# A change to a kernel

A Trainium2 kernel in raw Bass. Each change is traced through the code before it is run; then its result is given, and at the end why.

## The inputs

From the reference program:

~~~python
D_MODEL = 1024
BATCH = 1
SEQ = 256
DEPTH = 1
HEAD_DIM = 64
MIX_WIDTH = D_MODEL
ATT_HEADS = 8
GDN_HEADS = 8
ATT_WIDTH = ATT_HEADS * HEAD_DIM
GDN_WIDTH = GDN_HEADS * HEAD_DIM
MOBA_BLOCK = 256
MOBA_TOPK = 3
MOBA_QCHUNK = 32
GDN_CHUNK = 64
CONV_WIDTH = 4
D_FF = 4 * D_MODEL
REL_BUCKETS = 32
REL_MAX_EXACT = 16
REL_MAX_DIST = 128
EPS = 1e-6
IN_SIZES = [ATT_WIDTH, ATT_WIDTH, ATT_WIDTH, 3 * GDN_WIDTH, GDN_WIDTH, GDN_HEADS, GDN_HEADS]
IN_COLS = sum(IN_SIZES)
CONV_WIDTH_2 = D_MODEL
CONV_K = 3
RET_HEADS = 4
RET_QK_DIM = D_MODEL // RET_HEADS
RET_V_DIM = 2 * RET_QK_DIM
RET_QK = RET_HEADS * RET_QK_DIM
RET_V = RET_HEADS * RET_V_DIM
CHUNK = 128
ROPE_BASE = 10000.0
D_FF_2 = -(-8 * D_MODEL // (3 * 256)) * 256
IN_SIZES_2 = (CONV_WIDTH_2, CONV_WIDTH_2, CONV_WIDTH_2, RET_QK, RET_QK, RET_V, RET_V, D_MODEL, D_MODEL)
N_IN = sum(IN_SIZES_2)
_drawn_inputs = setup_inputs
def setup_inputs(seed=0):
    out = dict(first_inputs(seed))
    for name, value in second_inputs(seed + 1).items():
        if name != "x":
            out[name + "_2"] = value
    return out
def setup_inputs(seed=0):
    import zlib
    import numpy as np
    out = dict(_drawn_inputs(seed))
    spreads = {}
    factors = {'g_ret_2': 6.306, 'g_ffn_2': 3.732}
    for name, (base, spread) in spreads.items():
        noise = np.random.default_rng([zlib.crc32(name.encode()), seed]).standard_normal(out[name].shape)
        drawn = base * np.exp(spread * noise) if base else spread * noise
        out[name] = __import__('jax').numpy.asarray(drawn.astype(out[name].dtype))
    for name, factor in factors.items():
        out[name] = (out[name] * factor).astype(out[name].dtype)
    return out
~~~

## The kernel

This version passes the check below. Parts that the changes do not touch are left out, as marked.

~~~python
import math
from contextlib import ExitStack
import numpy as np
import concourse.bass as bass
from concourse import mybir
F32 = mybir.dt.float32
FR = mybir.dt.float32r
ALU = mybir.AluOpType
ACT = mybir.ActivationFunctionType
AXX = mybir.AxisListType.X
EPS = 1e-6
S = 256
# ... lines 13 to 24 left out
BASE = 8
# ... lines 26 to 31 left out
def table_gdn():
    i = np.arange(128)[:, None]
    j = np.arange(128)[None, :]
    same = i // BASE == j // BASE
    parts = [(i <= j).astype(np.float32), np.where(i == j, 1, NEG).astype(np.float32), np.ones((128, 128), np.float32),
             (same & (i < j)).astype(np.float32), same.astype(np.float32), (i % BASE == j).astype(np.float32),
# ... lines 38 to 123 left out
    def wait_ge(self, by, name):
        value = by.at[name] if self.strict else by.at.get(name, 1)
        if value and self.met.get(by, 0) < value:
            self.met[by] = value
            self.e.wait_ge(by.sem, value)
# ... lines 129 to 137 left out
def bc(a, n):
    return a.unsqueeze(2).broadcast_to([128, a.shape[1], n])
def rep(a, m):
    return a.unsqueeze(1).broadcast_to([128, m, a.shape[1]])
def cols(c):
    return slice(c * 512, c * 512 + 512)
# ... lines 144 to 151 left out
def place(k):
    c = k % 4 // 2 * 128
    return k // 4 * 2 + k % 2, slice(c, c + 128)
# ... lines 155 to 159 left out
def memory(nc, top):
    M = Memory()
    def sb(stack, name, shape, dt=F32):
        return stack.enter_context(nc.sbuf_tensor("t_" + name, shape, dt))
    M.banks = top.enter_context(nc.psum_tensor("banks", [128, 8, 512], F32))
    M.bank = [M.banks[:, i, :] for i in range(8)]
    M.raw = sb(top, "raw", [128, RR, U])
    M.wh = sb(top, "wh", [128, HR, U], FR)
    M.wl = sb(top, "wl", [128, HR, U], FR)
    M.hx = sb(top, "hx", [128, 8, 2, S], FR)
    M.hh, M.hl = M.hx[:, :, 0, :], M.hx[:, :, 1, :]
    M.x = sb(top, "x", [128, 2, D])
    M.xt = sb(top, "xt", [128, 2, D])
    M.ident = sb(top, "ident", [128, 128])
    M.small = sb(top, "small", [128, 256])
    st = M.st = sb(top, "st", [128, 128])
    M.half = sb(top, "half", [128, 128])
    hold = sb(top, "hold", [128, 2048])
    M.wbc = hold[:, 0:1024]
    M.rest = M.wbc.rearrange("p (i n) -> p i n", i=2)
    M.junk, M.junk2 = hold[:, 1024:1536], hold[:, 1536:2048]
    M.ms, M.mp, M.part, M.xpart = st[:, 0:2], st[:, 2:4], st[:, 4:8], st[:, 8:12]
    M.lg, M.sp = st[:, 16:24], st[:, 24:32]
    M.mv, M.rs = st[:, 40:44].rearrange("p (n w) -> p n w", w=2), st[:, 44:46]
    with ExitStack() as p1:
# ... lines 185 to 188 left out
        M.dU = sb(p1, "dU", [128, 16, 128])
        M.AT = hold[:].rearrange("p (s n) -> p s n", n=128)
        tab = M.tab = sb(p1, "tab", [128, 10, 128])
        gs = M.gs = sb(p1, "gs", [128, 256])
        M.rbc = sb(p1, "rbc", [128, S])[:]
        cin1 = cin[:].rearrange("p a b -> p (a b)")
        cout1 = cout[:].rearrange("p a s -> p (a s)")
        M.ng8 = kb[:, 0, 0:384]
        M.xT = cout1[:, 0:8 * S]
        M.X = cin1[:, 0:1024].rearrange("p (s n) -> p s n", s=16)
        M.sq = cin1[:, 0:2048]
        M.zz = cin1[:, 2048:3072].rearrange("p (t n) -> p t n", t=2)
        M.nearby = M.xt[:].rearrange("p t (s n) -> p (t s) n", n=128)
        M.XT = M.xt[:, 0, :].rearrange("p (s n) -> p s n", n=64)
        fold = tab[:, 7:10, :].rearrange("p a n -> p (a n)")
        M.levels = [fold[:, 64 * l:64 * l + 64] for l in range(len(LEVELS))]
        M.same64, M.eye64 = fold[:, 192:256], fold[:, 256:320]
        M.kd = tm[:, 0, 0:512]
        M.triu, M.unit_or_low, M.ones, M.near, M.same, delta, M.cap = (tab[:, i, :] for i in range(7))
        M.delta, M.ind = delta[:, 0:BASE], delta[:, 64:96]
        M.ab = M.dU[:, 0:2, :].rearrange("p a n -> p (a n)")
        M.sa, M.eb = (gs[:, i:i + 16].rearrange("p (c h) -> p c h", c=2) for i in (0, 16))
        M.sa1, M.eb1, M.sn = gs[:, 0:16], gs[:, 16:32], gs[:, 32:48]
        M.ea, M.beta, M.graw, M.gcum = gs[:, 48:56], gs[:, 56:72], gs[:, 72:88], gs[:, 88:104]
        M.fold = gs[:, 208:224]
        M.eg, M.kdx, M.rn, M.so = gs[:, 104:120], gs[:, 120:136], gs[:, 136:168], gs[:, 176:192]
        M.ab_ = M.ng8[:, 0:128].rearrange("p (s i) -> p s i", i=BASE)
        M.xc = M.ng8[:, 128:256].rearrange("p (s i) -> p s i", i=BASE)
        M.pr = M.ng8[:, 256:384].rearrange("p (s i) -> p s i", i=BASE)
        M.co = M.sq[:, 1024:2048]
        M.Ug = [heads(kb[:, g, :]) for g in range(2)]
        M.zt = tm[:, 0, 512:1024]
        M.vn, M.S1 = tm[:, 1, 0:512], tm[:, 1, 512:768]
        M.bk, M.nk = gs[:, 224:240], gs[:, 240:256]
        M.o_all = M.sq[:, 0:1024].rearrange("p (c n) -> p c n", c=2)
        M.qs, M.r1 = M.sq[:, 1024:1536], M.sq[:, 1536:2048]
        M.osq = kb[:].rearrange("p c n -> p (c n)")
# ... lines 226 to 242 left out
        M.up = sb(p2, "up", [128, 2, 512])
        M.tail = sb(p2, "tail", [128, 2, 512])
        M.rl = sb(p2, "rl", [128, 2, 512])
        M.sqb = sb(p2, "sqb", [128, 2, 512])
        M.mh = sb(p2, "mh", [128, 6, S], FR)
        M.ml = sb(p2, "ml", [128, 6, S], FR)
    with ExitStack() as p3:
        M.ya = sb(p3, "ya", [128, 2, D])
        M.Dm = sb(p3, "Dm", [128, 4, 512])
# ... lines 252 to 268 left out
        M.gt = sb(p3, "gt", [128, 4, S])
        M.rt = sb(p3, "rt", [128, 2, 512])
        M.ry = sb(p3, "ry", [128, 4, S])
        M.rh = sb(p3, "rh", [128, 4, S], FR)
        M.Dh, M.Dl = (sb(p3, n, [128, 2, 512], FR) for n in ("Dh", "Dl"))
        M.vh, M.vl = (sb(p3, n, [128, 2, 512], FR) for n in ("vh", "vl"))
        M.rlo = sb(p3, "rlo", [128, 4, S], FR)
        M.sg = sb(p3, "sg", [128, 2, 2, 512])
        M.gh = sb(p3, "gh", [128, 8, S], FR)
        M.gl_ = sb(p3, "gl_", [128, 8, S], FR)
        M.bn = sb(p3, "bn", [128, 2, 8])
    with ExitStack() as p4:
        M.gl = sb(p4, "gl", [128, 2, 512])
        M.gsum = sb(p4, "gsum", [128, 2, 512])
        M.usum = sb(p4, "usum", [128, 2, 512])
        M.gtail = sb(p4, "gtail", [128, 2, 512])
        M.utail = sb(p4, "utail", [128, 2, 512])
        M.fh = sb(p4, "fh", [128, 4, S], FR)
        M.fl = sb(p4, "fl", [128, 4, S], FR)
    return M
def build(nc, A, out):
    with ExitStack() as top:
        M = memory(nc, top)
# ... lines 292 to 306 left out
        def tensor(e):
# ... lines 308 to 321 left out
            def next_unit():
                i = unit[0]
                unit[0] += 1
                return i
# ... lines 326 to 362 left out
            def wide_unit(tile, arrived, by, name, mid=None, pair=None):
# ... lines 364 to 373 left out
                for k in range(8):
                    arrived(k)
                    for w in range(2):
                        for c in range(2):
                            wk = slice(k * 256 + c * 128, k * 256 + c * 128 + 128)
# ... lines 379 to 390 left out
            def a_unit(kind, name, act, arrived, ks, outs, first, last, hooks={}):
# ... lines 392 to 401 left out
                for n_, (t, kk) in enumerate(order):
                    arrived(ks[kk])
                    if first and t not in met:
                        met.add(t)
# ... lines 406 to 501 left out
            def roots():
# ... lines 503 to 505 left out
                for t in range(2):
                    q.wait_ge(PO, ("rstd", "in", t))
                    m = e.matmul(bank[b][:, t * 128:t * 128 + 128], M.ms[:, t:t + 1].broadcast_to([128, 128]), ident[:],
# ... lines 509 to 511 left out
            def gates():
# ... lines 513 to 515 left out
                q.wait_ge(DV, "fold")
                for c in range(2):
                    m = e.matmul(bank[b][:, c * 16:c * 16 + 16], M.ab[:, c * 128:c * 128 + 128], M.fold, start=True,
# ... lines 519 to 581 left out
            def att_scores(p):
# ... lines 583 to 587 left out
                for w, b in enumerate(bs):
                    r = slice(64 * w, 64 * w + 64)
                    e.matmul(bank[b][:, 0:128], M.qT[r, p, 0:128], M.kTa[r, p, 0:128], start=True, stop=True)
                for w, b in enumerate(bs):
                    r = slice(64 * w, 64 * w + 64)
# ... lines 593 to 616 left out
            for g in range(0, 8, 2):
# ... lines 618 to 621 left out
                for i in range(2):
                    for w, b in enumerate(bs):
                        c, h = (s0 + w + 2 * i) // 8, (s0 + w + 2 * i) % 8
                        p0 = 64 * w
                        t, j = slice(c * 128, c * 128 + 128), h // 2
# ... lines 627 to 643 left out
            def blocks(b, i, left, right):
                for a in range(2):
                    p = slice(64 * a, 64 * a + 64)
# ... lines 647 to 650 left out
            for g in range(2):
# ... lines 652 to 654 left out
                for i in range(8):
                    m = blocks(b, i, lambda p: M.XT[p, 8 * g + i, :], lambda p: M.eye64[p, :])
# ... lines 657 to 659 left out
            for l in range(len(LEVELS)):
                for g in range(2):
# ... lines 662 to 665 left out
                    for i in range(8):
                        m = blocks(b, i, lambda p: M.AT[p, 8 * g + i, p], lambda p: M.X[p, 8 * g + i, :])
                    m.then_inc(q.sem, q.tick(("U", l, g)))
                    drain(b, DV, ("Ug", l, g))
                    if l:
                        b = take(("Xi", l, g))
                        opened(b)
                        for i in range(8):
                            m = blocks(b, i, lambda p: M.X[p, 8 * g + i, :], lambda p: M.eye64[p, :])
# ... lines 675 to 679 left out
                for g in range(2):
# ... lines 681 to 685 left out
                    for i in range(8):
                        u, x = lambda p: M.Ug[g][p, i, :], lambda p: M.XT[p, 8 * g + i, :]
                        m = blocks(b, i, u, x) if l == len(LEVELS) - 1 else blocks(b, i, x, u)
# ... lines 689 to 695 left out
            def solve(c, rhs):
                b = solved[c] = take(("v", c))
                opened(b)
                for h in range(8):
                    for a in range(2):
                        p = slice(64 * a, 64 * a + 64)
# ... lines 702 to 704 left out
            def cross(c):
# ... lines 706 to 708 left out
                for h in range(8):
                    m = e.matmul(bank[b][64:128, h * 64:h * 64 + 64], M.AT[0:64, 8 * c + h, 64:128],
# ... lines 711 to 823 left out
            def scores(h):
# ... lines 825 to 827 left out
                for m_ in range(2):
                    a = slice(m_ * 128, m_ * 128 + 128)
# ... lines 830 to 865 left out
            for h in range(4):
# ... lines 867 to 872 left out
                for n, b in enumerate(bs):
# ... lines 874 to 876 left out
                    for m_ in range(2):
                        a = slice(m_ * S + n * 128, m_ * S + n * 128 + 128)
# ... lines 879 to 927 left out
            def added_back(t):
                for c in range(2):
                    drain(2 * t + c, DV, ("add", "ffn", t, c))
# ... lines 931 to 937 left out
            for t in range(2):
                ts_ = slice(t * 128, t * 128 + 128)
                for tile, b, i in pairs:
# ... lines 941 to 947 left out
                    for k in range(8):
                        q.wait_ge(DV, ("xl", "ffn", t, k))
                        for w in range(t + 1):
                            for c in range(2):
                                wk = slice(k * 256 + c * 128, k * 256 + c * 128 + 128)
# ... lines 953 to 976 left out
        def scalar(e):
# ... lines 978 to 989 left out
            def next_unit():
                hi(unit[0] + AHEAD)
                unit[0] += 1
# ... lines 993 to 1013 left out
            def norm_half(g, t, c):
                q.wait_ge(DV, ("add", g, t, c))
# ... lines 1016 to 1069 left out
            for t in range(2):
                q.wait_dma(LD[f"x{t}"])
                q.wait_ge(q, "junk")
                e.activation(M.AT[:, 8:16, :].rearrange("p s n -> p (s n)"), M.x[:, t, :], ACT.Square, scale=1.0 / 32,
# ... lines 1074 to 1433 left out
        def vector(e):
# ... lines 1435 to 1446 left out
            def next_unit():
                lo(unit[0] + AHEAD)
                unit[0] += 1
            def lo_piece(p, parts):
# ... lines 1451 to 1457 left out
                a = slice(p * n, p * n + n)
                e.tensor_tensor(M.wl[:, i % HR, a], M.raw[:, i % RR, a], M.wh[:, i % HR, a].bitcast(F32),
                                ALU.subtract).then_inc(q.sem, q.tick(("lo", i, p), *[("lo", i)] * (p == parts - 1)))
            def tt(o, a, b, op, *names):
                return e.tensor_tensor(o, a, b, op).then_inc(q.sem, q.tick(*names))
# ... lines 1463 to 1469 left out
            def norm_x(g, t):
                q.wait_ge(AC, ("xsq", g, t, 1))
                stt(M.ms[:, t:t + 1], M.xpart[:, 2 * t:2 * t + 1], EPS, M.xpart[:, 2 * t + 1:2 * t + 2], ALU.add,
                    ALU.add, ("ms", g, t))
# ... lines 1474 to 1492 left out
            def mean_square(g, t):
                q.wait_ge(AC, ("psq", g, t, 1))
                stt(M.mp[:, t:t + 1], M.part[:, 2 * t:2 * t + 1], EPS, M.part[:, 2 * t + 1:2 * t + 2],
                    ALU.add, ALU.add, ("mp", g, t))
            def post_half(g, t, c):
                q.wait_ge(PO, ("post", g, t))
                q.wait_ge(q, ("m", g, t, c))
                stt(M.x[:, t, cols(c)], M.xt[:, t, cols(c)], M.mp[:, t:t + 1], M.x[:, t, cols(c)], ALU.mult,
                    ALU.add, ("add", g, t, c))
# ... lines 1502 to 1536 left out
            for t in range(2):
                q.wait_ge(AC, ("xsq", t))
                ts(M.ms[:, t:t + 1], M.xpart[:, t:t + 1], EPS, None, ALU.add, None, ("ms", "in", t))
            q.wait_dma(LD["ident"])
            e.tensor_reduce(M.fold, ident[:].rearrange("p (g j) -> p j g", g=4)[:, 16:32, :], AXX, ALU.add).then_inc(
                q.sem, q.tick("fold"))
# ... lines 1543 to 1547 left out
            for c in range(2):
                q.wait_ge(PO, ("rstd", "in", c))
                stt(M.sa[:, c, :], pv[:, c, 0:8], M.ms[:, c:c + 1], par("dt_bias"), ALU.mult, ALU.add, "sa")
# ... lines 1551 to 1554 left out
            def scaled(u):
                q.wait_ge(PE, ("conv", u))
                q.wait_ge(AC, "rbc")
                tt(M.cin[:, 2 * u:2 * u + 2, 3:], halves(bank[at["conv", u]][:]), rep(M.rbc, 2), ALU.mult, ("cin", u))
# ... lines 1559 to 1564 left out
            tt(M.rrow, bank[at["bias"]][0:8, 0:384], M.ng, ALU.add, "row")
# ... lines 1566 to 1569 left out
            for u in range(6):
# ... lines 1571 to 1575 left out
                if u == 0:
                    q.wait_ge(AC, "eb1")
                    ts(M.eb1, M.eb1, 1.0, None, ALU.add, None, "eb2")
# ... lines 1579 to 1581 left out
                    stt(M.sn, M.sa1, 0.0, M.sn, ALU.max, ALU.add, "sn3")
                    q.wait_ge(q, "sn3")
                    q.wait_ge(AC, "ea")
                    stt(M.graw.rearrange("p (c h) -> p c h", c=2), M.sn.rearrange("p (c h) -> p c h", c=2), -1.0,
                        rep(M.ea, 2), ALU.mult, ALU.mult, "graw")
                elif u == 5:
                    next_unit()
                    next_unit()
                for k in range(1, 4):
                    for i in range(2):
                        a = 2 * u + i
                        q.wait_ge(AC if k == 1 else q, ("tap", a, k - 1))
                        stt(M.cout[:, a, :], M.cin[:, a, k:k + S], cw[:, a, k:k + 1], M.cout[:, a, :], ALU.mult,
                            ALU.add, ("tap", a, k))
                if u == 3:
                    q.wait_ge(PE, "sums")
                    b = at["sums"]
                    e.tensor_copy(M.gcum, bank[b][:, 0:16]).then_inc(q.sem, q.tick("gc"))
                    q.wait_ge(q, "gc")
                    tt(M.kdx, bank[b][:, 16:32], M.gcum, ALU.subtract, "kdx0")
            differences(0, 16)
            lo(9)
            next_unit()
            def keys(u):
                q.wait_ge(PE, ("qk", u))
                tt(M.kTa[:, 2 * u:2 * u + 2, :], halves(bank[at["qk", u]][:]), rep(M.rbc, 2), ALU.mult, ("qk", u))
            q.wait_ge(PE, "rn")
            for w, r, name in ((1, rk, "rk"), (0, rq, "rq")):
                for c in range(2):
                    o = (2 * w + c) * 128
                    sums = bank[at["rn"]][:, o:o + 128].rearrange("p (g x) -> p g x", g=4)[:, :, 0:2]
                    ts(r[:, c, :].rearrange("p (g x) -> p g x", x=2), sums, EPS, (64.0 * EPS, None)[w], ALU.add,
                       (ALU.mult, None)[w], name)
            q.wait_ge(q, "rk")
            bk = M.bk.rearrange("p (c h) -> p c h", c=2)
            e.reciprocal(bk, rk).then_inc(q.sem, q.tick("bk0"))
            q.wait_ge(q, "bk0")
            tt(M.bk, M.bk, M.beta, ALU.mult, "bk")
            q.wait_ge(AC, "dexp")
            q.wait_ge(q, "bk")
            tt(M.dU[:], M.dU[:], bc(M.bk, 128), ALU.mult, "db")
            q.wait_ge(AC, "kdx")
            tt(M.kdx, M.kdx, M.bk, ALU.mult, "kdx1")
            keys(0)
            q.wait_ge(q, "kdx1")
            q.wait_ge(PE, "kd")
            tt(heads(M.kd), heads(bank[at["kd"]][:]), bc(M.kdx[:, 0:8], 64), ALU.mult, "kd")
            next_unit()
            keys(1)
            def att_scores(h):
                nm = gs[:, 192 + 4 * (h % 4):194 + 4 * (h % 4)]
                parts = ((0, 128), (128, 384))
                P = M.Ps[h % 4]
                q.wait_ge(PE, ("S", h))
                if h >= 4:
                    q.wait_ge(PE, ("Pt", h - 4))
                q.wait_dma(LD[f"T{h}"], 32)
                for i, (l, r) in enumerate(parts):
                    stt(P[:, l:r], bank[at["S", h]][:, l:r], M.ms[:, i:i + 1], M.Ts[h % 4][:, l:r], ALU.mult, ALU.add,
                        ("P", h))
                q.wait_ge(q, ("P", h))
                for i, (l, r) in enumerate(parts):
                    e.tensor_reduce(nm[:, i:i + 1], P[:, l:r], AXX, ALU.max).then_inc(q.sem, q.tick(("nm0", h)))
                q.wait_ge(q, ("nm0", h))
                ts(nm, nm, -1.0, None, ALU.mult, None, ("nm", h))
            def att_norm(h):
                sm = gs[:, 194 + 4 * (h % 4):196 + 4 * (h % 4)]
                q.wait_ge(AC, ("exp", h))
                e.reciprocal(sm, sm).then_inc(q.sem, q.tick(("sm", h)))
                q.wait_ge(q, ("sm", h))
                for i, (l, r) in enumerate(((0, 128), (128, 384))):
                    ts(M.Ps[h % 4][:, l:r], M.Ps[h % 4][:, l:r], sm[:, i:i + 1], None, ALU.mult, None, ("Pn", h))
            def att_out(p):
                q.wait_ge(AC, ("oh", p))
                tt(M.hl[:, p, :], bank[3][:, 0:256], M.hh[:, p, :].bitcast(F32), ALU.subtract, ("ol", p))
            for g in range(8):
                s0 = 8 * (g // 4) + 4 * (g % 4 // 2) + g % 2
                v = bank[at["KQ", g]][:].rearrange("p (i w n) -> p i w n", i=2, w=2)
                a_, du = M.AT[:, s0:s0 + 3:2, :], M.dU[:, s0:s0 + 3:2, :]
                q.wait_ge(PE, ("KQ", g))
                q.wait_ge(q, "db")
# ... lines 1663 to 1680 stand in the diff
            att_scores(1)
            att_norm(0)
            att_norm(1)
            co4 = M.co.rearrange("p (s i j) -> p s i j", i=BASE, j=BASE)
            q.wait_ge(AC, ("co", 1))
            e.tensor_copy(M.xc, rep(M.delta, 16)).then_inc(q.sem, q.tick(("xc0", 0)))
            for j in range(BASE - 1):
                n = BASE - 1 - j
                q.wait_ge(q, ("xc0", j))
                tt(M.pr[:, :, 0:n], co4[:, :, j + 1:, j], M.xc[:, :, j:j + 1].broadcast_to([128, 16, n]), ALU.mult,
                   ("pr", j))
                q.wait_ge(q, ("pr", j))
                tt(M.xc[:, :, j + 1:], M.xc[:, :, j + 1:], M.pr[:, :, 0:n], ALU.add, ("xc0", j + 1))
            q.wait_ge(q, ("xc0", BASE - 1))
            tt(M.XT.rearrange("p s (b i) -> p s b i", i=BASE),
               M.xc.unsqueeze(2).broadcast_to([128, 16, 8, BASE]),
               M.same64.rearrange("p (b i) -> p b i", i=BASE).unsqueeze(1).broadcast_to([128, 16, 8, BASE]),
               ALU.mult, "XT")
            att_scores(2)
            att_scores(3)
            att_norm(2)
            att_norm(3)
            for l in range(len(LEVELS)):
                for g in range(2):
                    q.wait_ge(PE, ("U", l, g))
                    tt(M.Ug[g], heads(bank[at["U", l, g]][:]), rep(M.levels[l], 8), ALU.mult, ("Ug", l, g))
                att_out(l)
                if l >= 1:
                    next_unit()
                if l < 2:
                    for h in (2 * l + 4, 2 * l + 5):
                        att_scores(h)
                    for h in (2 * l + 4, 2 * l + 5):
                        att_norm(h)
            def to_second_half(c):
                q.wait_ge(PE, ("cross", c))
                e.tensor_copy(M.zt[64:128, :], bank[at["cross", c]][64:128, :]).then_inc(q.sem, q.tick(("zt", c)))
            att_out(3)
            to_second_half(0)
            next_unit()
            q.mark("attention")
            q.wait_ge(PE, "o0")
            e.tensor_copy(M.o_all[:, 0, :], bank[at["o0"]][:]).then_inc(q.sem, q.tick("oa"))
            eg1 = M.eg[:, 8:16].rearrange("p (j w) -> p j w", w=2)
            for which, dst in enumerate((M.r1, M.qs)):
                for w in range(2):
                    q.wait_ge(PE, ("onto", which, w))
                    tt(heads(dst).rearrange("p (j w) n -> p j w n", w=2)[:, :, w, :],
                       heads(bank[at["onto", which, w]][:, 0:256]), bc(eg1[:, :, w], 64), ALU.mult, ("onto", which, w))
                if which == 0:
                    q.wait_ge(q, ("onto", 0, 1))
                    q.wait_ge(PO, ("vb", 1))
                    tt(M.r1, M.tm[:, 1, 1024:1536], M.r1, ALU.subtract, "r1")
            next_unit()
            def gated_norm(c):
                o, so = M.o_all[:, c, :], M.so[:, c * 8:c * 8 + 8]
                q.wait_ge(AC, ("osq", c))
                e.tensor_reduce(so, heads(M.osq[:, c * 512:c * 512 + 512]), AXX, ALU.add).then_inc(
                    q.sem, q.tick(("so0", c)))
                q.wait_ge(q, ("so0", c))
                tt(so, so, rq[:, c, :], ALU.add, ("so1", c))
                if c:
                    lo_piece(0, 2)
                else:
                    to_second_half(1)
                q.wait_ge(PO, ("so", c))
                tt(heads(o), heads(o), bc(so, 64), ALU.mult, ("on", c))
                q.wait_ge(q, ("on", c))
                q.wait_ge(PO, ("zw", 1))
                tt(o, o, M.zz[:, c, :], ALU.mult, ("y", c))
            def turn_y(c):
                ts_ = slice(c * 128, c * 128 + 128)
                q.wait_ge(AC, ("yh", c))
                tt(M.hl[:, 4:8, ts_], quarters(bank[at["ty", c]][:]), M.hh[:, 4:8, ts_].bitcast(F32), ALU.subtract,
                   ("yl", c))
            gated_norm(0)
            lo(unit[0] + AHEAD)
            turn_y(0)
            q.wait_ge(PE, "o1")
            q.wait_ge(q, ("onto", 1, 1))
            tt(M.o_all[:, 1, :], bank[at["o1"]][:], M.qs, ALU.add, "o1")
# ... lines 1762 to 1768 left out
            def square(i):
# ... lines 1770 to 1774 left out
                else:
                    q.wait_ge(AC, ("tail", i))
                    tt(rl, both(M.banks, at["f", i], 0), halves(M.tail[:, q_, :]), ALU.add, ("fs", i))
# ... lines 1778 to 1788 left out
            for i in range(2, 16):
# ... lines 1790 to 1800 left out
                elif i == 10:
                    q.wait_ge(AC, "sp2")
                    stt(M.sp, M.lg, 0.0, M.sp, ALU.max, ALU.add, "sp3")
# ... lines 1804 to 1813 left out
            def whole(o, tile, name):
# ... lines 1815 to 1817 left out
                tt(o, both(M.banks, at[tile], 0), halves(M.rest[:, s, :]), ALU.add, name)
            for i in range(4):
# ... lines 1820 to 1828 left out
                for k in range(3):
                    for a in range(2):
# ... lines 1831 to 1836 left out
                        else:
                            q.wait_ge(q, ("cv", i, a, k - 1))
                            stt(M.cv[:, s, a, :], M.uc[:, s, a, k:k + S], w[:, k:k + 1], M.cv[:, s, a, :], ALU.mult,
                                ALU.add, ("cv", i, a, k))
# ... lines 1841 to 1853 left out
                stt(M.Dm[:, i, :], M.dist[:, 1, :], M.lg[:, 4 + i:5 + i], M.Dm[:, i, :], ALU.mult, ALU.add, ("D1", i))
            def rotate(h, w):
# ... lines 1856 to 1864 left out
                tt(halves(M.ra[:, w, 0, :]), v, rep(M.rope[:, 0, :], 2), ALU.mult, ("ra", h, w))
                tt(halves(M.ra[:, w, 1, :]), v, rep(M.rope[:, 1, :], 2), ALU.mult, ("rb", h, w), ("turned", h, w))
# ... lines 1867 to 1905 left out
            for h in range(4):
# ... lines 1907 to 1925 left out
                ts(M.rs, M.mv[:, :, 1], EPS, None, ALU.add, None, ("rs", h))
# ... lines 1927 to 1959 left out
            for t in range(2):
# ... lines 1961 to 1965 left out
                tt(m, m, M.ya[:, t, 0:512], ALU.add, ("mg", t, 0))
# ... lines 1967 to 1972 left out
            for t in range(2):
# ... lines 1974 to 1977 left out
                tt(m, m, M.ya[:, t, 512:1024], ALU.add, ("mg", t, 1))
# ... lines 1979 to 1983 left out
            def add_back(g, name, t, between=None):
                for c in range(2):
                    d = M.x[:, t, cols(c)]
                    q.wait_ge(PE, (name, t, c))
                    tt(d, d, bank[2 * t + c][:], ALU.add, ("add", g, t, c))
# ... lines 1989 to 2003 left out
            for i in range(11):
# ... lines 2005 to 2007 left out
                tt(halves(M.gsum[:, s, :]), both(M.banks, at["fg", i], 0), halves(M.gtail[:, s, :]), ALU.add,
# ... lines 2009 to 2011 left out
                tt(halves(M.usum[:, s, :]), both(M.banks, at["fu", i], 0), halves(M.utail[:, s, :]), ALU.add,
# ... lines 2013 to 2023 left out
            for t in range(2):
                for c in range(2):
                    d = M.x[:, t, cols(c)]
                    q.wait_ge(PE, ("ff", t, c))
                    tt(d, d, bank[2 * t + c][:], ALU.add, ("add", "out", t, c))
                    q.wait_dma(LD["g_final"])
                    q.wait_ge(q, ("add", "out", t, c))
# ... lines 2031 to 2036 left out
        def gpsimd(e):
            q = PO
            q.begin(e)
            def tt(o, a, b, op, *names):
                return e.tensor_tensor(o, a, b, op).then_inc(q.sem, q.tick(*names))
# ... lines 2042 to 2090 left out
            for c in range(2):
# ... lines 2092 to 2094 left out
                tt(z, z, rep(par("gdn_w"), 8), ALU.mult, ("zw", c))
# ... lines 2096 to 2115 left out
            for h in range(4):
                for w, dst in enumerate((M.qr, M.kr)):
# ... lines 2118 to 2120 left out
                    tt(dst[:, 2 * h + 1, :], va[:, 1], vb[:, 0], ALU.add, ("rot", h, w))
# ... lines 2122 to 2140 left out
        def sync(e):
# ... lines 2142 to 2155 left out
            for p in range(4):
                a = slice(p * 2 * S, p * 2 * S + 2 * S)
# ... lines 2158 to 2172 left out
            for t in range(2):
                for by, a in ((AC, slice(0, 384)), (DV, slice(384, 1024))):
# ... lines 2175 to 2187 left out
def kernel(**inputs):
# ... lines 2189 to 2208 left out
    for name, key in (("A_log", "A_log"), ("dt_bias", "dt_bias"), ("dec_f", "dec_f_2"), ("dec_b", "dec_b_2"),
                      ("gdn_w", "gdn_norm_w")):
        put(name, np.broadcast_to(g[key][0], (128, SM[name][1])))
# ... lines 2212 to 2231 left out
~~~

## The check

Each version is built for the chip and then run in the instruction-level simulator with its race detector on. The run must end, and the outputs must be finite and agree with the reference within bounds. A version can fail by a data race, a semaphore race, a deadlock, NaN or inf, wrong values, a read of memory that it has not written, or a refusal by the build. The simulator fills memory that was never written with NaN and refuses most reads of bytes that still belong to an earlier tile.

## Change 1, to the kernel above

~~~diff
--- before.py
+++ after.py
@@ -1663,18 +1663,20 @@
                 stt(a_, v[:, :, 1, :], -1.0, du, ALU.mult, ALU.mult, ("AT", g))
                 tt(du, v[:, :, 0, :], du, ALU.mult, ("dq", g))
             next_unit()
+            next_unit()
             q.wait_ge(q, ("AT", 7))
-            tt(M.nearby, M.AT, rep(M.near, 16), ALU.mult, "near")
+            for g in range(4):
+                a = slice(32 * g, 32 * g + 32)
+                tt(M.nearby[a, :, 0:32], M.AT[a, :, a], M.near[a, a].unsqueeze(1).broadcast_to([32, 16, 32]), ALU.mult,
+                   "near")
             q.wait_ge(q, "near")
-            blocks = M.nearby.rearrange("p s (b i) -> p s b i", i=BASE)
-            for n in (8, 4, 2):
-                tt(blocks[:, :, 0:n, :], blocks[:, :, 0:n, :], blocks[:, :, n:2 * n, :], ALU.add, ("fold", n))
-                q.wait_ge(q, ("fold", n))
+            blocks = M.nearby[:, :, 0:32].rearrange("p s (b i) -> p s b i", i=BASE)
+            tt(blocks[:, :, 0:2, :], blocks[:, :, 0:2, :], blocks[:, :, 2:4, :], ALU.add, "fold")
+            q.wait_ge(q, "fold")
             tt(M.ab_, blocks[:, :, 0, :], blocks[:, :, 1, :], ALU.add, "ab_")
             q.wait_ge(q, "ab_")
             tt(M.sq[:, 0:1024].rearrange("p (n j) -> p n j", j=BASE), bc(M.ng8[:, 0:128], BASE), rep(M.delta, 128),
                ALU.mult, "spread")
-            next_unit()
             next_unit()
             tt(M.AT, M.AT, rep(M.unit_or_low, 16), ALU.max, "A")
             att_scores(0)
~~~

### Trace

1. The diff, in order.
 - A second `next_unit()` now stands before `q.wait_ge(q, ("AT", 7))`, and one of the two after "spread" is gone.
 - The single [128,16,128] product into `M.nearby` becomes four [32,16,32] products. Product g reads `M.AT[a, :, a]` and `M.near[a, a]` and writes columns 0:32 of `M.nearby[a]`. All four tick "near".
 - The folds over n = 8, 4, 2 become one fold over n = 2. Its tick and its wait change from `("fold", n)` to the plain string "fold".
 - The "ab_" and "spread" lines keep their text.

2. Are the values kept? `M.near` is `same & (i < j)` with BASE 8.
 - g=0: rows 0..31 need only columns 0..31. Row 9 has its block at columns 8..15, which is compact block 1.
 - g=1: row 40 uses columns 40..47, which is also compact block 1.
 - g=3: row 127 uses columns 120..127, compact block 3.
 - The old version summed 16 blocks, 15 of them zero for any row. The new one sums 4, blocks 0+2 and 1+3, and then those two sums. A block of 8 never crosses a boundary of 32, so the result is the same numbers.

3. Are the operands legal? `M.near[a, a].unsqueeze(1).broadcast_to([32, 16, 32])` matches [32,16,32] on both sides. The two SBUF inputs and the output start at partition 0, 32, 64 or 96 together, so the two-quadrant hang that the Trainium skill describes for VectorE needs an input pair that does not occur here. Columns 0:32 are written for all 128 partitions before `blocks` reads them, and nothing now reads columns 32 and up through `blocks`.

4. Is the chain ordered? Four increments end in one "near" value. Repeated names already occur: `("P", h)` is ticked for both parts and then waited on once, before a reduce over both. `("nm0", h)` is used the same way. Those waits are sound only if the name holds the latest count. With that reading the "near" wait covers all four products, and "fold" then "ab_" are each waited for before the next reader.

5. Is "fold" free as a name? The vector stream has, much earlier, `e.tensor_reduce(M.fold, ident..., AXX, ALU.add).then_inc(q.sem, q.tick("fold"))`. The tensor stream's `gates()` has `q.wait_ge(DV, "fold")` before the matmul that takes `M.fold`. The old tuple keys `("fold", 8)`, `("fold", 4)` and `("fold", 2)` were distinct from that string. The new key is not.

6. Which count does PE get? `wait_ge` takes `by.at[name] if self.strict else by.at.get(name, 1)`. The default of 1 fits a first pass that gathers counts and a strict pass that uses them. PE waits on DV names, so `at` for DV must already be filled when the strict tensor stream is written. By step 4, the filled value is the last tick. Call the early count F1 and the late one F2. F2 comes after the whole conv section, the eight "AT"/"dq" pairs and four "near" ticks, well over a hundred increments later. The body of `tick` is left out; the repeated names support last-wins.

7. Can DV reach F2 while PE stands in `gates()`?
 - Before F2, DV must pass `q.wait_ge(PE, ("KQ", g))` for g = 0..7, and earlier `q.wait_ge(PE, "sums")` at u = 3.
 - "sums" gives `M.gcum`. It rests on `M.graw`, from `M.sn` and `M.sa`, whose inputs `pv[:, c, 0:8]` appear to be what the gates matmuls fold into 16 columns per half. That binding is left out.
 - PE issues in order, and likely the gate results feed everything up to KQ, so KQ likely cannot precede `gates()`.
 - DV therefore waits on PE results behind `gates()`, while PE sits in `gates()` waiting for `DV.sem >= F2`. The cycle closes on every schedule.

8. Could another tick lift the semaphore to F2 meanwhile? DV's semaphore rises only by DV's own completions, and DV stops at its first wait on a later PE result. No such increment exists in the printed lines.

9. The remaining place: the moved `next_unit()`. It calls `lo(unit[0] + AHEAD)` earlier, before "near" instead of after "spread", with three calls in total as before. The ring waits inside `lo` are left out, so whether this adds a second cycle stays open. It comes after the point where DV is already stuck.

10. Weighing. The arithmetic, shapes and quadrants hold. The certain fault is the reused name "fold", which raises the wait in `gates()` from F1 to F2, a count that itself depends on PE passing `gates()`. A duplicate-name refusal is unlikely, since repeated names occur in passing code. The forecast is a deadlock.

Verdict before the run: it deadlocks (chance of passing: 4 in 100).

### Result

The version deadlocked.

~~~text
DeadlockException: Deadlock detected!
simulate(): machine quiescent with 18 timeline(s) still parked — deadlock:
  Core 0: PE waits for DVE, DVE waits for PE.
  Core 0: PE is stuck at I-3341 (Matmult, kernel.py:518): dve_done (Sem102) is 21 and must be >= 134. DVE I-1614 (TensorScalarPtr, kernel.py:1468) would add 1, but comes 1 instruction after I-1613, where DVE is stuck; 721 more instructions would add to it.
  Core 0: DVE is stuck at I-1613 (EventSemaphore, just before kernel.py:1468): pe_done (Sem100) is 4 and must be >= 5. PE I-3342 (Matmult, kernel.py:518) would add 1, but comes 1 instruction after I-3341, where PE is stuck; 339 more instructions would add to it.
  Core 0: PL is stuck at I-378 (DMA
~~~

## Trying a fix

Steps 5 to 7 found this fault: PE I-3341 in `gates()` wants dve_done at 134 while it is 21, the late tick of "fold", and DVE I-1613 wants pe_done at 5 while it is 4, which I-3342 would give. A name of its own is needed.

~~~diff
--- before.py
+++ after.py
@@ -1672,6 +1672,6 @@
             q.wait_ge(q, "near")
             blocks = M.nearby[:, :, 0:32].rearrange("p s (b i) -> p s b i", i=BASE)
-            tt(blocks[:, :, 0:2, :], blocks[:, :, 0:2, :], blocks[:, :, 2:4, :], ALU.add, "fold")
-            q.wait_ge(q, "fold")
+            tt(blocks[:, :, 0:2, :], blocks[:, :, 0:2, :], blocks[:, :, 2:4, :], ALU.add, ("fold", 2))
+            q.wait_ge(q, ("fold", 2))
             tt(M.ab_, blocks[:, :, 0, :], blocks[:, :, 1, :], ALU.add, "ab_")
             q.wait_ge(q, "ab_")
~~~

With `("fold", 2)` the string "fold" again means only the tick of the reduction into `M.fold`, so `gates()` waits for an early count and the cycle opens. The fold, "ab_" and their waits keep their order. The other new name, "near", was already there. What remains open is the moved `next_unit()`, whose ring waits in `lo` are left out and which the deadlock may have hidden; three calls in all remain, so a pass is likelier. Chance of passing: 85 in 100.

The patched version passed the check.

The pass confirms that the reused key was the fault. The patch cures it, adds no order and gives up no part of the change; it was not run on a chip. The moved `next_unit()`, the compact products and the single fold pass with it, none tested alone. The forecast's "other new name" is false: the kernel before the change already ticked and waited on "near". No printed line shows another place to mend.

## Why change 1 failed

The rule is the code's: `wait_ge` looks up `by.at[name]`, so a wait on another engine's name that is ticked again later asks for the count of the last tick; where the way to that tick needs the waiting engine to go on, the wait never ends. Before the change the tuple keys kept the folds apart from the reduce. A chip would hang too: the late count is built into the wait, and the Trainium skill's page on debugging hangs lists unsatisfiable semaphore waits as a cause.

The trace in hindsight. The forecast was right, and steps 5 and 6 decided it. Step 2 is false in "row 127 uses columns 120..127": `near` needs i < j, so a row with i % 8 = 7 uses no column and has all 16 blocks zero, not just 15. The equality of sums still holds.

Step 7 rested on left-out lines in "the gate results feed everything up to KQ". The run shows a nearer stop: DVE waits for the matmul right behind the stuck one, not for "sums" or KQ. Step 6 inferred last-wins without seeing `tick`; the count that PE waited for and the pass after the key alone was changed bear it out. Step 9's doubt is settled: the patched version has the same move of `next_unit()`.

To carry over. When an edit renames or adds a tick in a table of named semaphore counts, search every engine's stream for that exact key. A later tick under a key that an engine waits on early can turn that wait into a cycle.
